# A change to a kernel

A Trainium2 kernel in Tile. Each change is traced through the code before it is run; then its result is given, and at the end why.

## The inputs

From the reference program:

~~~python
D_MODEL = 2048
BATCH = 1
SEQ = 256
DEPTH = 1
ATTN_HEADS = 8
HEAD_DIM = 128
ATTN_WIDTH = ATTN_HEADS * HEAD_DIM
CONV_WIDTH = D_MODEL // 2
CONV_K = 3
MOBA_BLOCK = 256
MOBA_TOP_K = 3
QUERY_CHUNK = 64
D_FF = 4 * D_MODEL
PLE_DIM = 256
RMS_EPS = 1e-6
IN_SIZES = (ATTN_WIDTH, ATTN_WIDTH, ATTN_WIDTH, CONV_WIDTH, CONV_WIDTH, CONV_WIDTH, D_MODEL, D_MODEL)
IN_COLS = sum(IN_SIZES)
kernel_name = 'hybrid_moba_shortconv_block'
_drawn_inputs = setup_inputs
def setup_inputs(seed: int = 0) -> dict:
    key = jax.random.key(seed)
    ks = jax.random.split(key, 16)
    f32 = jnp.float32
    def nrm(k, shape, scale):
        return jax.random.normal(k, shape, f32) * scale
    def gain(k, shape):
        return 1.0 + 0.05 * jax.random.normal(k, shape, f32)
    return {
        'x': nrm(ks[0], (BATCH, SEQ, D_MODEL), 1.0),
        'p': nrm(ks[1], (DEPTH, BATCH, SEQ, PLE_DIM), 1.0),
        'g_mix': gain(ks[2], (DEPTH, D_MODEL)),
        'w_in': nrm(ks[3], (DEPTH, D_MODEL, IN_COLS), D_MODEL ** -0.5),
        'g_q': gain(ks[4], (DEPTH, HEAD_DIM)),
        'g_k': gain(ks[5], (DEPTH, HEAD_DIM)),
        'w_conv': nrm(ks[6], (DEPTH, CONV_K, CONV_WIDTH), CONV_K ** -0.5),
        'w_attn_out': nrm(ks[7], (DEPTH, ATTN_WIDTH, D_MODEL), ATTN_WIDTH ** -0.5),
        'w_conv_out': nrm(ks[8], (DEPTH, CONV_WIDTH, D_MODEL), CONV_WIDTH ** -0.5),
        'w_o': nrm(ks[9], (DEPTH, D_MODEL, D_MODEL), D_MODEL ** -0.5),
        'g_mlp': gain(ks[10], (DEPTH, D_MODEL)),
        'w_up': nrm(ks[11], (DEPTH, D_MODEL, D_FF), D_MODEL ** -0.5),
        'w_down': nrm(ks[12], (DEPTH, D_FF, D_MODEL), D_FF ** -0.5),
        'g_ple': gain(ks[13], (DEPTH, D_MODEL)),
        'w_ple_gate': nrm(ks[14], (DEPTH, D_MODEL, D_MODEL), D_MODEL ** -0.5),
        'w_ple_proj': nrm(ks[15], (DEPTH, PLE_DIM, D_MODEL), PLE_DIM ** -0.5),
    }
def setup_inputs(seed=0):
    import zlib
    import numpy as np
    out = dict(_drawn_inputs(seed))
    spreads = {}
    factors = {'g_q': 8.0, 'g_k': 8.0, 'g_ple': 23.076}
    for name, (base, spread) in spreads.items():
        noise = np.random.default_rng([zlib.crc32(name.encode()), seed]).standard_normal(out[name].shape)
        drawn = base * np.exp(spread * noise) if base else spread * noise
        out[name] = __import__('jax').numpy.asarray(drawn.astype(out[name].dtype))
    for name, factor in factors.items():
        out[name] = (out[name] * factor).astype(out[name].dtype)
    return out
~~~

## The kernel

This version passes the check below.

~~~python
from contextlib import ExitStack
import concourse.bass as bass
import concourse.tile as tile
from concourse import mybir
from concourse.masks import make_causal_mask, make_identity
from concourse._compat import with_exitstack
F32 = mybir.dt.float32
F32R = mybir.dt.float32r
AF = mybir.ActivationFunctionType
ALU = mybir.AluOpType
AX = mybir.AxisListType
PSUM = bass.MemoryType.PSUM
N_BIG = 10
N_SLOT = 52
P = 128
S = 256
D = 2048
NT = S // P
HEADS = 8
HD = 128
CW = 512
KU = 4
UNIT = 2048
HALF = UNIT // 2
EPS = 1e-6
SCALE = HD ** -0.5
MASKED = -3.0e38
G_MIX, G_MLP, G_PLE, G_Q, G_K, W_CONV = 0, 16, 32, 48, 49, 50
N_VEC = W_CONV + 24
@with_exitstack
def hybrid_block_kernel(ctx: ExitStack, tc: tile.TileContext, ins: dict, out: bass.AP):
    nc = tc.nc
    const = ctx.enter_context(tc.tile_pool(name="const", bufs=1))
    wp = ctx.enter_context(tc.tile_pool(name="wp", bufs=N_BIG))
    bp = ctx.enter_context(tc.tile_pool(name="bp", bufs=N_SLOT))
    sm = ctx.enter_context(tc.tile_pool(name="sm", bufs=2))
    pp = ctx.enter_context(tc.tile_pool(name="pp", bufs=1, space=PSUM))
    def big(shape, dtype, name):
        return wp.tile(shape, dtype, tag="big", name=name)
    def slot(shape, dtype, name):
        return bp.tile(shape, dtype, tag="slot", name=name)
    banks = {"acc": [0, 1, 2, 3, 4, 5], "tr": [6, 7]}
    def psum(kind, shape, name):
        i = banks[kind].pop(0)
        banks[kind].append(i)
        return pp.tile(shape, F32, tag=f"b{i}", name=name)
    def bank(name):
        return psum("acc", [P, CW], name)
    vec = const.tile([P, N_VEC], F32, name="vec")
    nc.scalar.dma_start(vec, ins["vec"])
    half = const.tile([P, 8], F32, name="half")
    nc.vector.memset(half, -0.5)
    warm = const.tile([P, 8], F32, name="warm")
    nc.scalar.activation(warm, half, AF.Copy)
    ident = const.tile([P, P], F32, name="ident")
    make_identity(nc, ident)
    ones = const.tile([P, P], F32, name="ones")
    nc.gpsimd.memset(ones, 1.0)
    mask = const.tile([P, 3, P], F32, name="mask")
    make_causal_mask(nc, mask[:, 0, :], MASKED)
    nc.gpsimd.memset(mask[:, 1, :], 0.0)
    make_causal_mask(nc, mask[:, 2, :], MASKED)
    def col(i):
        return vec[:, i:i + 1]
    def rsqrt_mean(dst, sumsq, n, k):
        nc.vector.tensor_scalar(dst, sumsq, 1.0 / n, EPS, op0=ALU.mult, op1=ALU.add)
        nc.gpsimd.tensor_tensor(dst, dst, half[:, :k], op=ALU.pow)
    def split(hi, lo, src, gain=None):
        if gain is None:
            nc.scalar.activation(hi, src, AF.Copy)
            nc.vector.tensor_sub(lo, src, hi.bitcast(F32))
        else:
            nc.scalar.activation(hi, src, AF.Copy, scale=gain)
            nc.vector.scalar_tensor_tensor(lo, src, gain, hi.bitcast(F32), op0=ALU.mult, op1=ALU.subtract)
    def xsplit(xs, k, src, gain=None):
        x = slot([P, 2, S], F32R, "x")
        split(x[:, 0, :], x[:, 1, :], src, gain)
        xs[k] = x
    pending = []
    def run_pending(n):
        for _ in range(min(n, len(pending))):
            pending.pop(0)()
    def parts(name="w"):
        w = big([P, 2, HALF], F32R, name)
        return w[:, 0, :], w[:, 1, :]
    def split_half(raw, step=HALF, between=None):
        hi, lo = parts()
        for i in range(0, HALF, step):
            if between:
                between(i // step)
            split(hi[:, i:i + step], lo[:, i:i + step], raw[:, i:i + step])
        return hi, lo
    def load_unit(w):
        raw = big([P, UNIT], F32, "raw")
        nc.sync.dma_start(raw, w)
        return [split_half(raw[:, h * HALF:(h + 1) * HALF]) for h in range(2)]
    def load_half(w):
        raw = big([P, HALF], F32, "raw")
        nc.sync.dma_start(raw, w)
        return split_half(raw)
    def load_rows(w):
        raw = big([P, UNIT], F32, "raw")
        nc.sync.dma_start(raw.rearrange("p (n f) -> p n f", n=4), w.rearrange("n p f -> p n f"))
        src = raw.rearrange("p (n k m) -> p k n m", n=4, k=KU)
        halves = []
        for h in range(2):
            hi, lo = parts()
            view = [t.rearrange("p (k n m) -> p k n m", n=4, k=2) for t in (hi, lo)]
            split(view[0], view[1], src[:, 2 * h:2 * h + 2])
            halves.append((hi, lo))
        return halves
    def rows(units, xs, name, pops=1):
        nu = len(units)
        ps = [bank(f"ps_{name}_{t}") for t in range(NT)]
        for u, load in enumerate(units):
            wt = load()
            for j in range(KU):
                k = KU * u + j
                hi, lo = (p[:, (j % 2) * CW:(j % 2 + 1) * CW] for p in wt[j // 2])
                for t in range(NT):
                    xh, xl = (xs[k][:, i, t * P:(t + 1) * P] for i in range(2))
                    nc.tensor.matmul(ps[t], xh, hi, start=k == 0, stop=False)
                    nc.tensor.matmul(ps[t], xh, lo, start=False, stop=False)
                    nc.tensor.matmul(ps[t], xl, hi, start=False, stop=k == KU * nu - 1)
            run_pending(pops)
        return ps
    def qkv(c, load=load_unit):
        return [lambda u=u: load(ins["w_qkv"][c, u]) for u in range(4)]
    def tiles(wname, n, us=range(4)):
        w = ins[wname]
        return [lambda u=u: load_rows(w[n:n + 4, :, u * CW:(u + 1) * CW]) for u in us]
    def tile_of(wt, part, i):
        return wt[i // 8][part][:, (i % 8) * P:(i % 8 + 1) * P]
    def cols(wt, xs, name, at=0, nk=16, flush=None):
        ps = bank(f"ps_{name}")
        def high(k):
            nc.tensor.matmul(ps, tile_of(wt, 0, at + k), xs[k].rearrange("p a s -> p (a s)"), start=k == 0, stop=k == nk - 1)
        for k in range(nk - 1):
            if k == flush:
                run_pending(len(pending))
            high(k)
        for k in range(nk):
            nc.tensor.matmul(ps[:, S:], tile_of(wt, 1, at + k), xs[k][:, 0, :], start=False, stop=False)
        high(nk - 1)
        return ps
    def total(dst, ps):
        nc.scalar.activation(dst, ps[:, S:], AF.Copy)
        nc.vector.tensor_add(dst, ps[:, :S], dst)
    def temp(name):
        return sm.tile([P, S], F32, tag="temp", name=name, bufs=8)
    def square_sum(ss, i, src):
        if i == 0:
            nc.scalar.activation(ss, src, AF.Square)
        else:
            sq = sm.tile([P, 2, S], F32, tag="sq", name="sq", bufs=1)
            nc.scalar.activation(sq, src, AF.Square)
            nc.vector.tensor_add(ss, ss, sq)
    def rstd_columns(ss, name):
        ps = psum("tr", [P, NT], f"ps_ss_{name}")
        for t in range(NT):
            for i in range(2):
                nc.tensor.matmul(ps[:, t:t + 1], ss[:, i, t * P:(t + 1) * P], ones[:, 0:1], start=i == 0, stop=i == 1)
        rstd = const.tile([P, NT], F32, name=f"rstd_{name}")
        rsqrt_mean(rstd, ps, D, NT)
        return rstd
    def rstd_rows(rstd, name):
        diag = slot([P, NT, P], F32, f"diag_{name}")
        for t in range(NT):
            nc.vector.tensor_scalar_mul(diag[:, t, :], ident, rstd[:, t:t + 1])
        ps = psum("tr", [P, S], f"ps_rstd_{name}")
        nc.tensor.matmul(ps, ones, diag.rearrange("p t s -> p (t s)"), start=True, stop=True)
        row = const.tile([P, S], F32, name=f"rstd_row_{name}")
        nc.scalar.activation(row, ps, AF.Copy)
        return row
    xT, st0, xraw = {}, {}, {}
    ss0 = slot([P, 2, S], F32, "ss0")
    def load_first(w):
        raw = big([P, UNIT], F32, "raw")
        at = len(xraw)
        for i in range(KU):
            nc.sync.dma_start(raw[:, i * CW:(i + 1) * CW], w[:, i * CW:(i + 1) * CW])
            if i % 2 == 0:
                u = at + i // 2
                xraw[u] = slot([P, 2, S], F32, f"x_{u}")
                src = ins["xT"][u].rearrange("p (k s) -> p k s", s=S)
                if u == 0:
                    for k in range(2):
                        nc.sync.dma_start(xraw[u][:, k, :], src[:, k, :])
                else:
                    nc.sync.dma_start(xraw[u], src)
        def split_x(k):
            xsplit(xT, k, xraw[k // 2][:, k % 2, :], col(G_MIX + k))
        return [split_half(raw[:, h * HALF:(h + 1) * HALF], CW, lambda i: split_x(2 * (at + h) + i)) for h in range(2)]
    def x_stats():
        for u in range(8):
            pending.append(lambda u=u: square_sum(ss0, u, xraw[u]))
        pending.append(lambda: st0.update(col=rstd_columns(ss0, "mix")))
        pending.append(lambda: st0.update(row=rstd_rows(st0["col"], "mix")))
    qs, ks, vs = {}, {}, {}
    def tokens(ps, name):
        parts = []
        for t in range(NT):
            raw = slot([P, CW], F32, f"{name}_{t}")
            nc.scalar.activation(raw, ps[t], AF.Copy, scale=st0["col"][:, t:t + 1])
            parts.append(raw)
        return parts
    def qk_evac(ps, name):
        parts = tokens(ps, name)
        ssq = sm.tile([P, NT, 4], F32, tag="ssqh", name=f"ssq_{name}")
        for t in range(NT):
            junk = sm.tile([P, HD], F32, tag="junk", name="junk", bufs=1)
            for h in range(4):
                nc.scalar.activation(junk, parts[t][:, h * HD:(h + 1) * HD], AF.Square, accum_out=ssq[:, t, h:h + 1])
        rinv = sm.tile([P, NT, 4, 1], F32, tag="rinvh", name=f"rinv_{name}")
        rsqrt_mean(rinv.rearrange("p t h o -> p (t h o)"), ssq.rearrange("p t h -> p (t h)"), HD, NT * 4)
        for t in range(NT):
            heads = parts[t].rearrange("p (h d) -> p h d", d=HD)
            nc.vector.tensor_mul(heads, heads, rinv[:, t].to_broadcast([P, 4, HD]))
        return parts
    attnT = {}
    def head(h):
        c, o = h // 4, (h % 4) * HD
        st = {}
        def qk_transpose():
            ps = psum("tr", [P, 2, S], f"tr_qk_{h}")
            for i, src in enumerate((qs[c], ks[c])):
                for t in range(NT):
                    nc.tensor.transpose(ps[:, i, t * P:(t + 1) * P], src[t][:, o:o + HD], ident)
            qk = slot([P, 2, S], F32, f"qkT_{h}")
            for i, g in enumerate((G_Q, G_K)):
                nc.scalar.activation(qk[:, i, :], ps[:, i, :], AF.Copy, scale=col(g))
            st["qk"] = qk
        def scores():
            qk = st["qk"]
            ps = psum("tr", [P, 3, P], f"ps_s_{h}")
            nc.tensor.matmul(ps[:, 0, :], qk[:, 0, :P], qk[:, 1, :P], start=True, stop=True)
            nc.tensor.matmul(ps[:, 1:3, :], qk[:, 0, P:], qk[:, 1, :], start=True, stop=True)
            s = slot([P, 3, P], F32, f"s_{h}")
            nc.vector.scalar_tensor_tensor(s, ps, SCALE, mask, op0=ALU.mult, op1=ALU.add)
            nmax = sm.tile([P, NT], F32, tag="nmax", name=f"nmax_{h}")
            den = sm.tile([P, NT], F32, tag="den", name=f"den_{h}")
            for t, part in enumerate((s[:, 0, :], s[:, 1:3, :].rearrange("p a b -> p (a b)"))):
                nc.vector.tensor_reduce(nmax[:, t:t + 1], part, axis=AX.X, op=ALU.max, negate=True)
                nc.scalar.activation(part, part, AF.Exp, bias=nmax[:, t:t + 1], accum_out=den[:, t:t + 1])
            nc.vector.reciprocal(den, den)
            nc.vector.tensor_scalar_mul(s[:, 0, :], s[:, 0, :], den[:, 0:1])
            nc.vector.tensor_scalar_mul(s[:, 1:3, :], s[:, 1:3, :], den[:, 1:2])
            st["p"] = s
        def p_transpose():
            ps = psum("tr", [P, 3, P], f"tr_p_{h}")
            for i in range(3):
                nc.tensor.transpose(ps[:, i, :], st["p"][:, i, :], ident)
            pT = slot([P, 3, P], F32, f"pT_{h}")
            nc.scalar.activation(pT, ps, AF.Copy)
            st["pT"] = pT
        def values():
            pT = st["pT"]
            ps = psum("tr", [P, S], f"ps_o_{h}")
            nc.tensor.matmul(ps, vs[c][0][:, o:o + HD], pT[:, 0:2, :], start=True, stop=False)
            nc.tensor.matmul(ps[:, P:], vs[c][1][:, o:o + HD], pT[:, 2, :], start=False, stop=True)
            xsplit(attnT, h, ps)
        pending.extend((qk_transpose, scores, p_transpose, values))
    for c in range(2):
        if c == 0:
            ps_q = rows(qkv(0, load_first), xT, "q0")
            x_stats()
            ps_k = rows(qkv(2), xT, "k0", pops=3)
            qs[c], ks[c] = qk_evac(ps_q, "q0"), qk_evac(ps_k, "k0")
        else:
            qs[c] = qk_evac(rows(qkv(1), xT, "q1"), "q1")
            ks[c] = qk_evac(rows(qkv(3), xT, "k1"), "k1")
        vs[c] = tokens(rows(qkv(4 + c), xT, f"v{c}"), f"v{c}")
        for h in range(4 * c, 4 * c + 4):
            head(h)
    w_in = ins["w_in"]
    row0 = st0["row"]
    convT = {}
    for j in range(8):
        cc, cx, cb = temp("cc"), temp("cx"), temp("cb")
        for i, dst in ((1, cc), (2, cx), (0, cb)):
            total(dst, cols(load_unit(w_in[8 * i + j]), xT, f"conv{i}_{j}"))
            nc.vector.tensor_mul(dst, dst, row0)
            run_pending(1)
        u = sm.tile([P, S + 2], F32, tag="u", name=f"u_{j}")
        nc.gpsimd.memset(u[:, 0:2], 0.0)
        nc.vector.tensor_mul(u[:, 2:], cc, cx)
        y = temp("y")
        nc.scalar.activation(y, u[:, 2:], AF.Copy, scale=col(W_CONV + 16 + j))
        nc.vector.scalar_tensor_tensor(y, u[:, 1:S + 1], col(W_CONV + 8 + j), y, op0=ALU.mult, op1=ALU.add)
        nc.vector.scalar_tensor_tensor(y, u[:, 0:S], col(W_CONV + j), y, op0=ALU.mult, op1=ALU.add)
        nc.vector.tensor_mul(y, y, cb)
        xsplit(convT, j, y)
    def transposed(n, src, done):
        ps = psum("tr", [P, 2, S], f"tr_{n}")
        for i in range(2):
            o = (n + i) % 4 * P
            for t in range(NT):
                nc.tensor.transpose(ps[:, i, t * P:(t + 1) * P], src[t][:, o:o + P], ident)
        done(n, ps)
    mT = {}
    def split_m(n, ps):
        for i in range(2):
            xsplit(mT, n + i, ps[:, i, :])
    for c in range(4):
        gates = []
        for i in range(2):
            ps = rows(tiles("w_in", 24 + 16 * i + 4 * c), xT, f"g{i}_{c}", pops=2)
            g = [slot([P, CW], F32, f"g{i}_{c}_{t}") for t in range(NT)]
            for t in range(NT):
                nc.scalar.activation(g[t], ps[t], AF.Sigmoid, scale=st0["col"][:, t:t + 1])
            gates.append(g)
        run_pending(len(pending))
        for i, xs in enumerate((attnT, convT)):
            ps = rows(tiles("w_branch", 4 * c, range(2 * i, 2 * i + 2)), xs, f"y{i}_{c}")
            for t in range(NT):
                nc.vector.tensor_mul(gates[i][t], ps[t], gates[i][t])
        for t in range(NT):
            nc.vector.tensor_add(gates[0][t], gates[0][t], gates[1][t])
        for n in (4 * c, 4 * c + 2):
            pending.append(lambda n=n, m=gates[0]: transposed(n, m, split_m))
    r = {}
    def add_to_r(n, ps):
        dst = r[n // 2][:, n % 2, :]
        for i in range(2):
            nc.vector.tensor_add(dst, ps[:, i * S:(i + 1) * S], dst)
    for u in range(8):
        r[u] = slot([P, 2, S], F32, f"r_{u}")
        nc.sync.dma_start(r[u], ins["xT"][u].rearrange("p (k s) -> p k s", s=S))
    hT = {}
    ss1 = slot([P, 2, S], F32, "ss1")
    for n in range(16):
        add_to_r(n, cols(load_unit(ins["w_o"][n]), mT, f"o_{n}", flush=12))
        xsplit(hT, n, r[n // 2][:, n % 2, :], col(G_MLP + n))
        if n % 2 == 1:
            square_sum(ss1, n // 2, r[n // 2])
    hP = {}
    row1 = None
    ss2 = slot([P, 2, S], F32, "ss2")
    d = {}
    def end_r(n, ps):
        u = n // 2
        nc.vector.tensor_add(r[u], ps, r[u])
        for i in range(2):
            xsplit(hP, n + i, r[u][:, i, :], col(G_PLE + n + i))
        square_sum(ss2, u, r[u])
    for q in range(4):
        uT = {}
        ready = []
        for n in range(16):
            ready.append(cols(load_unit(ins["w_up"][16 * q + n]), hT, f"up_{q}_{n}"))
            if q == 0 and n == 0:
                rstd1 = rstd_columns(ss1, "mlp")
                continue
            if q == 0 and n == 1:
                row1 = rstd_rows(rstd1, "mlp")
            for ps in ready:
                a = temp("a")
                total(a, ps)
                nc.vector.scalar_tensor_tensor(a, a, 0.0, row1, op0=ALU.max, op1=ALU.mult)
                nc.scalar.activation(a, a, AF.Square)
                xsplit(uT, len(uT), a)
            ready = []
        for c in range(4):
            ps = rows(tiles("w_down", 16 * q + 4 * c), uT, f"dn_{q}_{c}")
            for t in range(NT):
                if q == 0:
                    d[c, t] = slot([P, CW], F32, f"d_{c}_{t}")
                    nc.scalar.activation(d[c, t], ps[t], AF.Copy)
                else:
                    nc.vector.tensor_add(d[c, t], ps[t], d[c, t])
            if q == 3:
                for n in (4 * c, 4 * c + 2):
                    pending.append(lambda n=n, m=(d[c, 0], d[c, 1]): transposed(n, m, end_r))
    praw = slot([P, 2, S], F32, "p")
    nc.sync.dma_start(praw, ins["pT"].rearrange("p (k s) -> p k s", s=S))
    pT = {}
    for k in range(2):
        xsplit(pT, k, praw[:, k, :])
    def finish(n, gate, proj):
        y = temp(f"o_{n}")
        total(y, gate)
        nc.vector.tensor_mul(y, y, row2)
        nc.scalar.activation(y, y, AF.Sigmoid)
        if n < 15:
            z = temp(f"proj_{n}")
            total(z, proj)
        else:
            z = proj[:, :S]
        nc.vector.tensor_mul(y, z, y)
        nc.vector.tensor_add(y, y, r[n // 2][:, n % 2, :])
        nc.sync.dma_start(out[n * P:(n + 1) * P, :], y)
    ready = []
    for n in range(16):
        wt = load_unit(ins["w_ple_gate"][n])
        if n % 4 == 0:
            wproj = load_half(ins["w_ple_proj"][n // 4])
        gate = cols(wt, hP, f"pg_{n}", flush=12)
        if n < 15:
            proj = cols([wproj], pT, f"proj_{n}", at=2 * (n % 4), nk=2)
        else:
            proj = bank("ps_proj_15")
            for k in range(2):
                wh, wl = (p[:, (6 + k) * P:(7 + k) * P] for p in wproj)
                xh, xl = (pT[k][:, i, :] for i in range(2))
                nc.tensor.matmul(proj[:, :S], wh, xh, start=k == 0, stop=False)
                nc.tensor.matmul(proj[:, :S], wh, xl, start=False, stop=False)
                nc.tensor.matmul(proj[:, :S], wl, xh, start=False, stop=k == 1)
        ready.append((n, gate, proj))
        if n == 0:
            rstd2 = rstd_columns(ss2, "ple")
            continue
        if n == 1:
            row2 = rstd_rows(rstd2, "ple")
        for args in ready:
            finish(*args)
        ready = []
def _chunks(w):
    import numpy as _np
    k, n = w.shape
    w = w.reshape(k // (KU * P), KU, P, n // CW, CW).transpose(3, 0, 2, 1, 4)
    return _np.ascontiguousarray(w).reshape(n // CW, k // (KU * P), P, UNIT)
def _tiles(w):
    import numpy as _np
    k, n = w.shape
    w = w.reshape(k // D, 16, P, n // P, P).transpose(0, 3, 2, 1, 4)
    return _np.ascontiguousarray(w).reshape(-1, P, UNIT)
def kernel(**inputs):
    import numpy as _np
    import concourse.bacc as _bacc
    from concourse.bass_utils import run_bass_kernel_spmd as _run
    a = {k: _np.asarray(v) for k, v in inputs.items()}
    def pairs(v):
        t = v.T.reshape(-1, 2, P, S).transpose(0, 2, 1, 3)
        return _np.ascontiguousarray(t).reshape(-1, P, 2 * S)
    lay = {"xT": pairs(a["x"][0]), "pT": pairs(a["p"][0, 0])[0]}
    rows = [a[k][0].reshape(-1, P) for k in ("g_mix", "g_mlp", "g_ple", "g_q", "g_k", "w_conv")]
    lay["vec"] = _np.ascontiguousarray(_np.concatenate(rows, axis=0).T)
    w_in = a["w_in"][0]
    lay["w_qkv"] = _chunks(w_in[:, :3 * HEADS * HD])
    lay["w_in"] = _tiles(w_in[:, 3 * HEADS * HD:])
    lay["w_branch"] = _tiles(_np.concatenate([a["w_attn_out"][0], a["w_conv_out"][0]], axis=0))
    for k in ("w_o", "w_up", "w_down", "w_ple_gate"):
        lay[k] = _tiles(a[k][0])
    w = a["w_ple_proj"][0].reshape(2, P, 4, 4, P).transpose(2, 1, 3, 0, 4)
    lay["w_ple_proj"] = _np.ascontiguousarray(w).reshape(4, P, HALF)
    nc = _bacc.Bacc("TRN2", target_bir_lowering=False, num_devices=1)
    ins = {
        k: nc.dram_tensor(f"in_{k}_dram", v.shape, mybir.dt.from_np(v.dtype), kind="ExternalInput").ap()
        for k, v in lay.items()
    }
    out = nc.dram_tensor("out_dram", (D, S), F32, kind="ExternalOutput").ap()
    with tile.TileContext(nc) as tc:
        hybrid_block_kernel(tc, ins, out)
    r = _run(nc, [{f"in_{k}_dram": v for k, v in lay.items()}], core_ids=[0])
    return _np.ascontiguousarray(r.results[0]["out_dram"].T).reshape(1, S, D)
~~~

## The check

Each version is built for the chip and then run in the instruction-level simulator with its race detector on. The run must end, and the outputs must be finite and agree with the reference within bounds. A version can fail by a data race, a semaphore race, a deadlock, NaN or inf, wrong values, a read of memory that it has not written, or a refusal by the build. The simulator fills memory that was never written with NaN and refuses most reads of bytes that still belong to an earlier tile. Tile gives a tile its slot at its first write; tiles of one tag take their slots in the order in which the code first writes them, while other ready work may be reordered; a deadlock over slots is found when the kernel is built.

## Change 1, to the kernel above

~~~diff
--- before.py
+++ after.py
@@ -10,8 +10,8 @@
 ALU = mybir.AluOpType
 AX = mybir.AxisListType
 PSUM = bass.MemoryType.PSUM
-N_BIG = 10
-N_SLOT = 52
+N_BIG = 11
+N_SLOT = 50
 P = 128
 S = 256
 D = 2048
@@ -35,6 +35,7 @@
     bp = ctx.enter_context(tc.tile_pool(name="bp", bufs=N_SLOT))
     sm = ctx.enter_context(tc.tile_pool(name="sm", bufs=2))
     pp = ctx.enter_context(tc.tile_pool(name="pp", bufs=1, space=PSUM))
+    dram = ctx.enter_context(tc.tile_pool(name="dram", bufs=1, space=bass.MemoryType.DRAM))
     def big(shape, dtype, name):
         return wp.tile(shape, dtype, tag="big", name=name)
     def slot(shape, dtype, name):
@@ -319,58 +320,166 @@
         for n in (4 * c, 4 * c + 2):
             pending.append(lambda n=n, m=gates[0]: transposed(n, m, split_m))
     r = {}
-    def add_to_r(n, ps):
+    def add_to_r(n, src):
         dst = r[n // 2][:, n % 2, :]
         for i in range(2):
-            nc.vector.tensor_add(dst, ps[:, i * S:(i + 1) * S], dst)
+            nc.vector.tensor_add(dst, src[:, i * S:(i + 1) * S], dst)
     for u in range(8):
         r[u] = slot([P, 2, S], F32, f"r_{u}")
         nc.sync.dma_start(r[u], ins["xT"][u].rearrange("p (k s) -> p k s", s=S))
     hT = {}
     ss1 = slot([P, 2, S], F32, "ss1")
+    r_kept = [dram.tile([P, 2, S], F32, tag=f"r{u}", name=f"r_kept_{u}") for u in range(4)]
     for n in range(16):
         add_to_r(n, cols(load_unit(ins["w_o"][n]), mT, f"o_{n}", flush=12))
         xsplit(hT, n, r[n // 2][:, n % 2, :], col(G_MLP + n))
         if n % 2 == 1:
             square_sum(ss1, n // 2, r[n // 2])
+            if n // 2 < 4:
+                nc.sync.dma_start(r_kept[n // 2], r[n // 2])
     hP = {}
     row1 = None
     ss2 = slot([P, 2, S], F32, "ss2")
-    d = {}
+    uT, u_raw, sums, wS = {}, {}, {}, {}
+    banks["acc"], banks["tr"] = [4, 5, 6], [2, 3]
+    prod = {}
+    def load_pair(j):
+        q, k = j // 8, 2 * (j % 8)
+        raw = big([P, UNIT], F32, "raw_s")
+        src = ins["w_down"][16 * q:16 * q + 8, :, k * P:(k + 2) * P]
+        nc.sync.dma_start(raw.rearrange("p (n f) -> p n f", n=8), src.rearrange("n p f -> p n f"))
+        wS[j] = {"raw": raw.rearrange("p (n k m) -> p n k m", n=8, k=2)}
+    def split_first(j):
+        w = wS[j]
+        raw = w["raw"]
+        hi, lo = parts("w_b")
+        view = [t.rearrange("p (k n m) -> p k n m", n=4, k=2) for t in (hi, lo)]
+        split(view[0], view[1], raw[:, 0:4].rearrange("p n k m -> p k n m"))
+        w["B11"], w["B21"] = ((hi[:, i * CW:(i + 1) * CW], lo[:, i * CW:(i + 1) * CW]) for i in range(2))
+        t = big([P, 4, CW], F32, "t_raw")
+        tv = [t[:, i, :].rearrange("p (n m) -> p n m", n=4) for i in range(4)]
+        b11, b12, b21, b22 = raw[:, 0:4, 0], raw[:, 4:8, 0], raw[:, 0:4, 1], raw[:, 4:8, 1]
+        nc.vector.tensor_sub(tv[0], b11, b12)
+        nc.vector.tensor_sub(tv[1], b22, b12)
+        nc.vector.tensor_add(tv[2], b22, tv[0])
+        nc.vector.tensor_sub(tv[3], tv[2], b21)
+        w["t"] = t
+        hi, lo = (slot([P, 4, P], F32R, f"b22_{i}") for i in range(2))
+        split(hi, lo, b22)
+        w["B22"] = tuple(v.rearrange("p n m -> p (n m)") for v in (hi, lo))
+    def split_sums(j, i):
+        hi, lo = parts("w_t")
+        split(hi, lo, wS[j]["t"][:, 2 * i:2 * i + 2, :].rearrange("p a f -> p (a f)"))
+        for n, name in enumerate((("T1", "T3"), ("T2", "T4"))[i]):
+            wS[j][name] = hi[:, n * CW:(n + 1) * CW], lo[:, n * CW:(n + 1) * CW]
+    def sum_u(j):
+        a = u_raw.pop(j)
+        a11, a12, a21, a22 = (a[:, k, t * P:(t + 1) * P] for t in range(2) for k in range(2))
+        s = slot([P, 4, P], F32, "s_raw")
+        nc.vector.tensor_add(s[:, 0, :], a21, a22)
+        nc.vector.tensor_sub(s[:, 1, :], s[:, 0, :], a11)
+        nc.vector.tensor_sub(s[:, 2, :], a11, a21)
+        nc.vector.tensor_sub(s[:, 3, :], a12, s[:, 1, :])
+        hi, lo = (slot([P, 4, P], F32R, f"s_{i}") for i in range(2))
+        split(hi, lo, s)
+        for i in range(4):
+            sums[j, f"S{i + 1}"] = hi[:, i, :], lo[:, i, :]
+    PRODUCTS = ((("P1", "A11", "B11"), ("P2", "A12", "B21")), (("P5", "S1", "T1"), ("P7", "S3", "T3")),
+                (("P6", "S2", "T2"), ("P4", "A22", "T4"), ("P3", "S4", "B22")))
+    def pair_part(j, i):
+        for name, a, b in PRODUCTS[i]:
+            if j == 0:
+                prod[name] = pp.tile([P, CW], F32, tag=f"b{int(name[1]) - 1}", name=name)
+            if a[0] == "A":
+                at = slice((int(a[1]) - 1) * P, int(a[1]) * P)
+                xh, xl = (uT[2 * j + int(a[2]) - 1][:, h, at] for h in range(2))
+            else:
+                xh, xl = sums[j, a]
+            wh, wl = wS[j][b]
+            nc.tensor.matmul(prod[name], xh, wh, start=j == 0, stop=False)
+            nc.tensor.matmul(prod[name], xh, wl, start=False, stop=False)
+            nc.tensor.matmul(prod[name], xl, wh, start=False, stop=j == 31)
+    def evacuated(ps, name):
+        st = slot([P, CW], F32, name)
+        nc.scalar.activation(st, ps, AF.Copy)
+        return st
+    def up_done(k, ps):
+        st = evacuated(ps, "up")
+        a = temp("a")
+        nc.vector.tensor_add(a, st[:, :S], st[:, S:])
+        nc.vector.scalar_tensor_tensor(a, a, 0.0, row1, op0=ALU.max, op1=ALU.mult)
+        if k % 2 == 0:
+            u_raw[k // 2] = slot([P, 2, S], F32, "u_raw")
+        u = u_raw[k // 2][:, k % 2, :]
+        nc.scalar.activation(u, a, AF.Square)
+        xsplit(uT, k, u)
+        if k % 2 == 1:
+            sum_u(k // 2)
+    def enter_ple(u, first):
+        for i in range(2):
+            xsplit(hP, 2 * u + i, r[u][:, i, :], col(G_PLE + 2 * u + i))
+        square_sum(ss2, 0 if first else u + 1, r[u])
     def end_r(n, ps):
         u = n // 2
         nc.vector.tensor_add(r[u], ps, r[u])
-        for i in range(2):
-            xsplit(hP, n + i, r[u][:, i, :], col(G_PLE + n + i))
-        square_sum(ss2, u, r[u])
-    for q in range(4):
-        uT = {}
-        ready = []
-        for n in range(16):
-            ready.append(cols(load_unit(ins["w_up"][16 * q + n]), hT, f"up_{q}_{n}"))
-            if q == 0 and n == 0:
+        enter_ple(u, n == 0)
+    def end_products():
+        p1 = evacuated(prod["P1"], "p1")
+        u2, c11, u3, c12, c21, c22 = (slot([P, CW], F32, n) for n in ("u2", "c11", "u3", "c12", "c21", "c22"))
+        nc.vector.tensor_add(u2, prod["P6"], p1)
+        nc.vector.tensor_add(c11, prod["P2"], p1)
+        nc.vector.tensor_add(u3, prod["P7"], u2)
+        nc.vector.tensor_sub(c21, u3, prod["P4"])
+        nc.vector.tensor_sub(c12, u2, prod["P5"])
+        nc.vector.tensor_sub(c22, u3, prod["P5"])
+        nc.vector.tensor_add(c12, c12, prod["P3"])
+        banks["tr"] = [0, 5]
+        for n, m in ((0, (c11, c21)), (2, (c11, c21)), (4, (c12, c22)), (6, (c12, c22))):
+            pending.append(lambda n=n, m=m: transposed(n, m, end_r))
+    queue = [(j, i) for j in range(32) for i in range(3)]
+    ready = []
+    for g in range(96):
+        q, n = g // 24, g % 24
+        if g == 3:
+            banks["acc"] = [7]
+        many = 0 if g < 3 else 1 if g < 88 else 3
+        for j, i in queue[:many + 2] if g >= 2 else ():
+            if i == 0 and j not in wS:
+                load_pair(j)
+        for j, i in queue[:many]:
+            if i == 0:
+                split_first(j)
+            else:
+                split_sums(j, i - 1)
+        if n < 16:
+            ps = cols(load_unit(ins["w_up"][16 * q + n]), {k: hT[k] for k in range(16)}, f"up_{q}_{n}")
+            ready.append((16 * q + n, ps))
+            if g == 0:
                 rstd1 = rstd_columns(ss1, "mlp")
-                continue
-            if q == 0 and n == 1:
-                row1 = rstd_rows(rstd1, "mlp")
-            for ps in ready:
-                a = temp("a")
-                total(a, ps)
-                nc.vector.scalar_tensor_tensor(a, a, 0.0, row1, op0=ALU.max, op1=ALU.mult)
-                nc.scalar.activation(a, a, AF.Square)
-                xsplit(uT, len(uT), a)
-            ready = []
-        for c in range(4):
-            ps = rows(tiles("w_down", 16 * q + 4 * c), uT, f"dn_{q}_{c}")
-            for t in range(NT):
-                if q == 0:
-                    d[c, t] = slot([P, CW], F32, f"d_{c}_{t}")
-                    nc.scalar.activation(d[c, t], ps[t], AF.Copy)
-                else:
-                    nc.vector.tensor_add(d[c, t], ps[t], d[c, t])
-            if q == 3:
-                for n in (4 * c, 4 * c + 2):
-                    pending.append(lambda n=n, m=(d[c, 0], d[c, 1]): transposed(n, m, end_r))
+            else:
+                if g == 1:
+                    row1 = rstd_rows(rstd1, "mlp")
+                for args in ready:
+                    up_done(*args)
+                ready = []
+        else:
+            m = n - 8
+            ps = cols(load_unit(ins["w_down"][16 * q + m]), {k: uT[16 * q + k] for k in range(16)}, f"dn_{q}_{m}")
+            add_to_r(m, evacuated(ps, "dn"))
+            if q == 3 and m % 2 == 1:
+                enter_ple(m // 2, False)
+        for j, i in queue[:many]:
+            pair_part(j, i)
+        del queue[:many]
+        if not queue and prod:
+            end_products()
+            prod = {}
+        run_pending(1)
+        if g == 84:
+            for u in range(4):
+                r[u] = slot([P, 2, S], F32, f"r_{u}")
+                nc.sync.dma_start(r[u], r_kept[u])
+    banks["acc"] = [1, 2, 3, 4, 6, 7]
     praw = slot([P, 2, S], F32, "p")
     nc.sync.dma_start(praw, ins["pT"].rearrange("p (k s) -> p k s", s=S))
     pT = {}
~~~

### Trace

1. The hunks, in order.
 - `N_BIG` goes 10 to 11 and `N_SLOT` 52 to 50. A DRAM pool is added.
 - `add_to_r` takes any source. `r_kept` is four DRAM tiles, stored after `square_sum`.
 - `d` and the q/c loop go. `load_pair`, `split_first`, `split_sums`, `sum_u`, `pair_part`, `up_done`, `enter_ple`, `end_products` and the 96-trip `g` loop come in.
 - Banks: acc `[4,5,6]`, then `[7]`; tr `[2,3]`, then `[0,5]`; prod tags b0 to b6; at the end acc `[1,2,3,4,6,7]`.
 - `ss2` is now updated through `enter_ple(u, first)`.

2. Space, in bytes per partition. big 11*8192 = 90112 and slot 50*2048 = 102400. sm: temp 8192, sq 2048, junk 512, u 2*1056, four small tags 256, so 13120. const: vec 320, half and warm 64, ident and ones 1024, mask 1536, three rstd 96, three rows 3072, so 6112. The sum is 211744, and the Trainium skill's SBUF page leaves about 208 KiB = 212992. It fits by about 1,100.

3. PSUM banks. Do product banks meet other users? At g=0..2 the acc banks are 4, 5, 6, with tr on 2 and 3. At g=3 acc becomes `[7]`. P1 and P2 take b0, b1 at g=3; P5, P7 take b4, b6 at g=4; P6, P4, P3 take b5, b3, b2 at g=5. The earlier tiles of those tags are read by `evacuated` or the rstd code before then in code order, with no later reader. Each product has one bank to itself, with one `start` at j=0 and `stop` at j=31, so no other group clears its has_written bits. After `end_products`, tr uses b0 and b5, whose readers (p1, u2) precede. Closed.

4. Algebra. `tv[0]` = b11-b12 = -T1 of the usual form, so P5 is negated. `c12 = u2 - P5 + P3` and `c22 = u3 - P5` match that. `tv[1]` = b22-b12 (T3), `tv[2]` = b22-b12+b11 (T2), `tv[3]` = T2-b21 (T4), and `c21 = u3 - P4`. S1..S4 come from a11..a22 in the order t0k0, t0k1, t1k0, t1k1. `split_sums(j, 0)` names T1 and T3 from tv[0], tv[1]; `split_sums(j, 1)` names T2 and T4. Consistent. The outputs serve n = 0..7, and m = 8..15 come from `cols` with `add_to_r`.

5. Operand legality. Every `end_products` instruction takes at most one PSUM input: `prod["P6"], p1`, `prod["P2"], p1`, `prod["P7"], u2` and so on. `up_done` adds two halves of an SBUF copy. No GpSimd operation touches PSUM. DMAs move SBUF to DRAM and back. Closed.

6. Producers before consumers. The queue starts at g=3, with item g-3. `load_pair(0)` is traced at g=2 (`queue[:2]`). `sum_u(0)` runs at g=1, `pair_part(0,0)` at g=3. At a middle trip g=39, item 36 is j=12, i=0. uT[24] and uT[25] come from q=1, n=8 and 9, at g=32 and 33. For the last pair, uT[63] is made at g=87 and item j=31 starts at index 93, after it. Good.

7. Big slots. At most: w_b, t, w_t, a prefetched raw_s and the raw plus two halves of `load_unit`. B11 and B21 end with item 0 and T1/T3 with item 1, so eleven buffers are not exceeded in a cycle.

8. Small slots, near the peak. Do 50 suffice at g=85, after the four reloads of g=84? hT 16, r 8, uT 48..61 are 14, sums for j=27..29 are 6, b22 2, u_raw 1, s_raw 1: 48. The new hi and lo make 50. Exactly full, and it fits. At g=86: hT 16, r 8, uT 14, sums 8, b22 2, st, u_raw: 50; st is freed before uT[62] is written. At g=87 the last reader of hT (`cols` for n=15) precedes the u writes, so 16 slots come back. The reload of `r[0..3]` at g=84 reads DRAM tiles written in the w_o loop. No cycle shows.

9. Who writes `ss2` first? `ss2 = slot([P, 2, S], F32, "ss2")` writes nothing. The only updates are in `enter_ple`: `square_sum(ss2, 0 if first else u + 1, r[u])`. Index 0 does `activation(ss, src, AF.Square)`, a pure write. Any other does `tensor_add(ss, ss, sq)`, a read and a write. Only `end_r` with n == 0 passes `first` true; the `g` loop passes False.

10. When does `end_r(0)` run? The queue holds 96 items. g=3..87 take one each: 85. g=88 takes 3 (88), g=89 3 (91), g=90 3 (94), g=91 the last 2. So `end_products` is traced at g=91, and its first pending, `transposed(0, ..., end_r)`, in `run_pending(1)` at the end of that trip.

11. When does the loop call run first? At g=89: q=3, n=17, m=9, odd, so `enter_ple(4, False)`. This is `square_sum(ss2, 5, r[4])`: `nc.vector.tensor_add(ss2, ss2, sq)`. Does anything write `ss2` before? The earlier `pending` work is the mT transposes, flushed in the w_o loop; it does not touch ss2. `end_r` is not yet queued. So the add reads a tile with no writer. Its slot comes at this same instruction and previously held some other tile of tag slot, since dozens have passed through the 50.

12. Could reordering save it? The read is an operand of the instruction that first writes the tile. The later activation at g=91 follows it in program order as a write after it, so tracked dependencies keep it behind. No schedule puts a writer ahead.

13. Second effect: g=91 first does `enter_ple(5, False)` and then `end_r(0)` overwrites ss2 by Square. The sums of r[4] and r[5] would be lost, so rstd2 would be too large even if the stale read were let through. u = 6 and 7 (g=93, 95) and 1..3 (g=92..94) do add afterwards.

14. Weighing. Space, banks, algebra, slots and operands close. The fault of step 11 is certain on every schedule and comes first in the run; the wrong normaliser of step 13 lies behind it. The forecast is a refused read of bytes `ss2` never received, which still belong to an earlier slot tile.

Verdict before the run: it reads memory that it has not written, or goes out of bounds (chance of passing: 3 in 100).

### Result

The version read memory that it had not written, or went out of bounds.

~~~text
RuntimeError: Attempt to read data for sbuf tensor ss2_5029 (id: 571) accessed memory that's potentially conflicting with
  - x_4738 (line 42, id: 542)
~~~

## Trying a fix

Step 11 found it: `ss2_5029` (id 571) is the accumulator read at g=89; `x_4738` (id 542, line 42, in `slot`) is the earlier tile still owning those bytes. The repair must make `enter_ple(4, ...)` the overwriting first call and let `end_r(0)` add, which also cures step 13.

~~~diff
--- before.py
+++ after.py
@@ -423,5 +423,5 @@
         u = n // 2
         nc.vector.tensor_add(r[u], ps, r[u])
-        enter_ple(u, n == 0)
+        enter_ple(u, False)
     def end_products():
         p1 = evacuated(prod["P1"], "p1")
@@ -468,5 +468,5 @@
             add_to_r(m, evacuated(ps, "dn"))
             if q == 3 and m % 2 == 1:
-                enter_ple(m // 2, False)
+                enter_ple(m // 2, m == 9)
         for j, i in queue[:many]:
             pair_part(j, i)
~~~

At g=89 the Square now writes `ss2` without reading it; the other seven calls, from g=91 to g=95, add through `sq`, so all eight groups are counted once. Slots are first written in the same code order, and space is unchanged. The refusal came late, so the unrun tail is short: the transposes on b0 and b5, the products' sums and the PLE stage. Wrong values there, or the accuracy of the seven-product sums, are the remaining risk. Chance of passing: 87 in 100.

The patched version passed the check.

The run confirms the cure in the simulator; the patched version was not run on a chip. `ss2` is now initialised by `enter_ple(4, True)` at g=89, and `end_r(0)` adds. Nothing of the change is given up and no order is added beyond what the accumulation needs. The two lines were tested only together. Everything traced after that trip, including the PLE stage, is now checked too. No other printed accumulator has this slip.

## Why change 1 failed

The deciding rule is in `square_sum`: index 0 writes the accumulator, and every other index reads it first. So the call with index 0 has to come earliest and only once. Before the change, `end_r` was the only caller and its n = 0 came first, which protected these lines.

A chip would be harmed too (not run): at g=91 the Square discards the stale bytes, but also the sums of `r[4]` and `r[5]`.

The trace in hindsight. Steps 9 to 11 decided it: who writes `ss2` first, then the trip numbers g=89 against g=91. Recounted, the 211744 bytes of step 2, the 50 slots of step 8 and the 96 items of step 10 hold. One reason in step 3 is wrong without changing its conclusion: the last tiles of b0 and b1 before P1 and P2 come from the `w_o` loop and are read by the `tensor_add` in `add_to_r`, not by `evacuated` or the rstd code. Those reads also come earlier in code order. Step 7 gave its bound on the big slots without a count per trip, and its list is one `w_t` short for g=88 to g=91: each of these trips calls `split_sums` twice, in code order, before `pair_part` reads either tile. The patched version keeps that code, so its build settles the doubt, as it does for the full slot pool of step 8. The lost sums of step 13 are a second effect of the same wrong order, which the failing run did not reach.

To carry over. When a change reorders the calls on an accumulator whose index 0 initialises it, or gives it another caller, find the trip at which each caller first runs, and check that the initialising call is the earliest and is made only once.
